# A change to a kernel

A Trainium2 kernel in Tile. Each change is traced through the code before it is run; then its result is given, and at the end why.

## The inputs

From the reference program:

~~~python
D_MODEL = 1024
BATCH = 1
SEQ = 256
DEPTH = 2
GRID_W = 64
CTX_LEN = 256
CHUNK = 64
N_MIXERS = 2
RET_HEADS = 4
RET_QK = D_MODEL
RET_V = 2 * D_MODEL
RET_DK = RET_QK // RET_HEADS
RET_DV = RET_V // RET_HEADS
RET_IN = 2 * RET_QK + 2 * RET_V
GLA_HEADS = 4
GLA_K = D_MODEL // 2
GLA_V = D_MODEL
GLA_DK = GLA_K // GLA_HEADS
GLA_DV = GLA_V // GLA_HEADS
GLA_GATE_RANK = 16
GLA_TAU = 16.0
GLA_IN = 2 * GLA_K + 2 * GLA_V + 2 * GLA_GATE_RANK
D_FF = ((8 * D_MODEL // 3 + 255) // 256) * 256
N_EXPERTS = 8
TOP_K = 2
D_FF_EXPERT = 7 * D_MODEL // 2
ROPE_BASE = 10000.0
EPS = 1e-6
N_RET = (DEPTH + 1) // 2
N_GLA = DEPTH // 2
kernel_name = 'hybrid_retention_gla_moe_prefix_dit'
_drawn_inputs = setup_inputs
def setup_inputs(seed: int = 0) -> dict:
    key = jax.random.key(seed)
    keys = iter(jax.random.split(key, 32))
    f32 = jnp.float32
    d = D_MODEL
    def nrm(shape, scale):
        return jax.random.normal(next(keys), shape, f32) * scale
    base_decay = jnp.log(-jnp.log1p(-(2.0 ** (-5.0 - jnp.arange(RET_HEADS, dtype=f32)))))
    return {
        'x': nrm((BATCH, SEQ, d), 1.0),
        'c': nrm((BATCH, d), 1.0),
        'ctx': nrm((BATCH, CTX_LEN, d), 1.0),
        'c_ctx': nrm((d,), 1.0),
        'ada_w': nrm((DEPTH, d, 6 * d), 0.5 * d ** -0.5),
        'ada_b': nrm((DEPTH, 6 * d), 0.02),
        'norm_mix_g': 1.0 + nrm((DEPTH, d), 0.02),
        'norm_ffn_g': 1.0 + nrm((DEPTH, d), 0.02),
        'final_g': 1.0 + nrm((d,), 0.02),
        'ret_w_in': nrm((N_RET, d, RET_IN), d ** -0.5),
        'ret_log_decay': base_decay[None, None, :] + nrm((N_RET, 2, RET_HEADS), 0.1),
        'ret_gn_w': 1.0 + nrm((N_RET, RET_V), 0.02),
        'ret_gn_b': nrm((N_RET, RET_V), 0.02),
        'ret_w_out': nrm((N_RET, RET_V, d), RET_V ** -0.5),
        'gla_w_in': nrm((N_GLA, d, GLA_IN), d ** -0.5),
        'gla_w_gate_up': nrm((N_GLA, 2, GLA_GATE_RANK, GLA_K), GLA_GATE_RANK ** -0.5),
        'gla_b_gate': nrm((N_GLA, 2, GLA_K), 0.1),
        'gla_norm_g': 1.0 + nrm((N_GLA, GLA_V), 0.02),
        'gla_w_out': nrm((N_GLA, GLA_V, d), GLA_V ** -0.5),
        'ffn_w_gate': nrm((N_RET, d, D_FF), d ** -0.5),
        'ffn_w_up': nrm((N_RET, d, D_FF), d ** -0.5),
        'ffn_w_down': nrm((N_RET, D_FF, d), D_FF ** -0.5),
        'moe_w_router': nrm((N_GLA, d, N_EXPERTS), d ** -0.5),
        'moe_w_gate': nrm((N_GLA, N_EXPERTS, d, D_FF_EXPERT), d ** -0.5),
        'moe_w_up': nrm((N_GLA, N_EXPERTS, d, D_FF_EXPERT), d ** -0.5),
        'moe_w_down': nrm((N_GLA, N_EXPERTS, D_FF_EXPERT, d), D_FF_EXPERT ** -0.5),
    }
def setup_inputs(seed=0):
    import zlib
    import numpy as np
    out = dict(_drawn_inputs(seed))
    spreads = {}
    factors = {'norm_mix_g': 3.826,
     'norm_ffn_g': 4.301,
     'final_g': 3.003,
     'ret_gn_w': 8.0,
     'ret_gn_b': 8.0,
     'gla_b_gate': 5.438,
     'gla_norm_g': 8.0}
    for name, (base, spread) in spreads.items():
        noise = np.random.default_rng([zlib.crc32(name.encode()), seed]).standard_normal(out[name].shape)
        drawn = base * np.exp(spread * noise) if base else spread * noise
        out[name] = jnp.asarray(drawn.astype(out[name].dtype))
    for name, factor in factors.items():
        out[name] = (out[name] * factor).astype(out[name].dtype)
    return out
~~~

## The kernel

This version passes the check below. Parts that the changes do not touch are left out, as marked.

~~~python
from contextlib import ExitStack
from itertools import chain, cycle
import concourse.bass as bass
import concourse.tile as tile
from concourse import mybir
from concourse._compat import with_exitstack
F32 = mybir.dt.float32
F32R = mybir.dt.float32r
AF = mybir.ActivationFunctionType
OP = mybir.AluOpType
P = 128
D = 1024
KT = D // P
# ... lines 14 to 16 left out
BUFS = {"raw": 4, "wlo": 3, "whi": 3}
STREAMS = ((0, slice(256, 512)), (1, slice(0, 256)))
@with_exitstack
def tile_hybrid(ctx: ExitStack, tc: tile.TileContext, a, out):
    nc = tc.nc
    cp = ctx.enter_context(tc.tile_pool(name="cp", bufs=1))
    wp = ctx.enter_context(tc.tile_pool(name="wp", bufs=3))
    state = {"pieces": 2}
    def held(ends=None):
        order = ExitStack()
        for ins in state.get("hold", ()) if ends is None else ends:
            order.enter_context(tc.issue_after(ins))
        return order
    def slot(kind, dt=F32R):
        where = next(state["plan"][kind]) if "plan" in state else "a"
# ... lines 32 to 36 left out
    def wraw(src, cuts=None):
        k = src.shape[1]
        v = slot("raw", F32)[:, :k * src.shape[2]].rearrange("p (k n) -> p k n", k=k)
        with held(state.get("queue", ())):
            for ns in cuts or (slice(0, src.shape[2]),):
                i = nc.sync.dma_start(v[:, :, ns], src[:, :, ns])
        if "queue" in state:
            state["queue"] = [i.ins]
        return v
    def wsplit(src, lo_engine=nc.vector, cuts=None):
        if state.get("ready"):
            return state["ready"].pop(0)
        raw = wraw(src, cuts)
        k, n = src.shape[1:]
        hi, lo = (slot(kind)[:, :k * n].rearrange("p (k n) -> p k n", k=k) for kind in ("whi", "wlo"))
        with held():
            step = k // state["pieces"]
            for ns in cuts or (slice(0, n),):
                for ks in (slice(i, i + step) for i in range(0, k, step)):
                    state["split"] = nc.scalar.copy(hi[:, ks, ns], raw[:, ks, ns])
                    state["lost"] = lo_engine.tensor_tensor(lo[:, ks, ns], raw[:, ks, ns], hi[:, ks, ns].bitcast(F32), OP.subtract)
        return hi, lo
    def rows(w, r0, nr, c0, ncol):
        return w[r0:r0 + nr, c0:c0 + ncol].rearrange("(k p) n -> p k n", p=P)
    def mm3(ps, lh, ll, rh, rl, first, last):
        nc.tensor.matmul(ps, lh, rh, start=first, stop=False)
        nc.tensor.matmul(ps, lh, rl, start=False, stop=False)
        nc.tensor.matmul(ps, ll, rh, start=False, stop=last)
    tp = ctx.enter_context(tc.tile_pool(name="tp", bufs=3))
    pro = ExitStack()
    pr = pro.enter_context(tc.tile_pool(name="pr", bufs=1, reuse_waits="tile"))
    tokens = [pr.tile([P, 2, D], F32, name=n) for n in ("tok_ctx", "tok_lat")]
    base = cp.tile([P, 257], F32, name="base")
    junk = pr.tile([P, D], F32, name="junk")
# ... lines 71 to 85 left out
    nc.scalar.dma_start(ld, a["ret_log_decay"][0].unsqueeze(0).to_broadcast([P, 2, 4]))
    ident = base[:, 0:128]
    fold = base[:, 128:256]
    one = cp.tile([P, 1], F32, name="one")
    nc.vector.memset(one, 1.0)
    ones = one.to_broadcast([P, P])
    inv = cp.tile([P, 1], F32, name="inv")
    nc.vector.memset(inv, 1.0 / D)
    epsc = cp.tile([P, 1], F32, name="epsc")
    nc.vector.memset(epsc, EPS)
    act = ExitStack()
    ap = act.enter_context(tc.tile_pool(name="ap", bufs=1, side="right", reuse_waits="tile"))
    xs = [ap.tile([P, KT, 256], F32, tag=f"x{i}", name=f"x{i}") for i in range(2)]
    hh = ap.tile([P, KT, NTOK], F32R, name="hh")
    hl = ap.tile([P, KT, NTOK], F32R, tag="hl", name="hl")
    vecT = cp.tile([P, 128], F32, name="vecT")
    wrt = cp.tile([P, KT, 8], F32, name="wrt")
    adabT = cp.tile([P, 96], F32, name="adabT")
    cT = cp.tile([P, KT, 32], F32, name="cT")
    nc.vector.memset(cT, 0.0)
    mods = [cp.tile([P, 48, 2], F32, name=f"mod{i}") for i in range(2)]
    def new_ps(name="ps", bufs=None, tag="ps"):
        return state["pp"].tile([P, 512], F32, tag=tag, name=name, bufs=bufs or state["banks"])
    def gain(layer, which, base_col, A=None, ks=slice(0, KT)):
        A = A or cp.tile([P, KT, 2], F32, name=f"A{layer}{which}")
        n = ks.stop - ks.start
        g = vecT[:, base_col + ks.start:base_col + ks.stop].unsqueeze(2).to_broadcast([P, n, 2])
        sc = mods[layer][:, which * 24 + 8 + ks.start:which * 24 + 8 + ks.stop, :]
        nc.vector.scalar_tensor_tensor(A[:, ks, :], sc, 1.0, g, OP.add, OP.mult)
        return A
    def ada_raw(layer, c, hf):
        return wraw(rows(a["ada_w"][layer], hf * 512, 512, c * 512, 512))
    def ada_cols(layer, c0, n):
        ada_flush()
        ps = new_ps("psada")
        raw = wraw(rows(a["ada_w"][layer], 0, D, c0, n))
        for k in range(KT):
            g = 32 * (k % 4)
            nc.tensor.matmul(ps[g:g + 32, :n], cT[:, k, :], raw[:, k, :], start=k < 4, stop=k >= 4)
        ada_end(layer, c0, n, ps)
    def ada_chunk(layer, c):
        ada_flush()
        ps = new_ps("psada")
        for hf in range(2):
            raw = (state.get("ada_raw") or [ada_raw(layer, c, hf)]).pop(0)
            for k in range(4):
                nc.tensor.matmul(ps[32 * k:32 * k + 32, :], cT[:, hf * 4 + k, :], raw[:, k, :],
                                 start=hf == 0, stop=hf == 1)
        ada_end(layer, c * 512, 512, ps)
    def ada_end(layer, c0, n, ps):
        part = tp.tile([P, NTOK], F32, tag="sq", bufs=2, name="part")[:, :n]
        nc.vector.transpose(part, ps[:, :n])
# ... lines 138 to 156 stand in the diff
            self.adder = nc.gpsimd
        def square(self, kt):
            if kt == 0:
                self.acc = tp.tile([P, 256], F32, tag="acc", name="acc", bufs=2)
            sq = self.acc if kt == 0 else tp.tile([P, 256], F32, tag="half", name="sq")
            self.squared = nc.scalar.activation(sq, xs[self.s][:, kt, :], AF.Square).ins
            if kt == KT - 1:
                self.sq = sq
            elif kt:
                self.adder.tensor_tensor(self.acc, self.acc, sq, OP.add)
        def stat(self):
            self.root(self.mean(), 1.0)
        def mean(self):
            ps = new_ps("psms")
            for i in range(2):
                for t in (self.acc, self.sq):
                    self.meant = nc.tensor.matmul(ps[:, i:i + 1], t[:, i * 128:i * 128 + 128], inv,
                                                  start=t is self.acc, stop=t is self.sq).ins
            return ps[:, 0:2]
        def root(self, mean, scale):
            w = tp.tile([P, 8], F32, tag="rs", name="rs", bufs=2)
            m, t, r, u = (w[:, 2 * i:2 * i + 2] for i in range(4))
            nc.vector.tensor_scalar(m, mean, scale, EPS, OP.mult, OP.add)
# ... lines 180 to 183 left out
            nc.vector.tensor_scalar(u, u, -0.5, 1.5, OP.mult, OP.add)
            nc.vector.tensor_tensor(r, r, u, OP.mult)
            dg = tp.tile([P, 256], F32, tag="half", name="dg")
# ... lines 187 to 190 left out
        def spread(self):
            ps = new_ps("psr")[:, 0:256]
            nc.tensor.matmul(ps, ones, self.dg, start=True, stop=True)
            self.r = tp.tile([P, 256], F32, tag="rstd", name="rstd", bufs=2)
            nc.scalar.copy(self.r, ps)
        def apply(self, *kts):
            s, sl = self.s, self.sl
            A = self.A() if callable(self.A) else self.A
            for kt in kts:
                tmp = tp.tile([P, 256], F32, tag="half", name="tmp")
                B = mods[self.layer][:, self.which * 24 + kt, s:s + 1]
                nc.vector.scalar_tensor_tensor(tmp, xs[s][:, kt, :], A[:, kt, s:s + 1], self.r, OP.mult, OP.mult)
                nc.scalar.activation(hh[:, kt, sl], tmp, AF.Identity, bias=B)
                nc.vector.scalar_tensor_tensor(hl[:, kt, sl], tmp, B, hh[:, kt, sl].bitcast(F32), OP.add, OP.subtract)
# ... lines 205 to 210 left out
    class Boundary:
        def __init__(self, layer, which, base_col, order):
            A = []
            def get():
                if not A:
                    A.append(gain(layer, which, base_col))
                return A[0]
            self.order = order
            self.first, self.second = (Norm(layer, which, get, st) for st in order)
# ... lines 220 to 240 left out
    def add_gated(mt, ps, layer, which, streams, off=0):
        for s, sl in streams:
            g = mods[layer][:, which * 24 + 16 + mt, s:s + 1]
            i = nc.vector.scalar_tensor_tensor(xs[s][:, mt, :], ps[:, sl.start - off:sl.stop - off], g, xs[s][:, mt, :],
                                               OP.mult, OP.add)
            state["added"] = i.ins
    with ExitStack() as ph:
        p0 = ExitStack()
        state["pp"] = p0.enter_context(tc.tile_pool(name="pp", bufs=8, space=bass.MemoryType.PSUM))
        state["banks"] = 8
        ps = new_ps("psv")
        nc.tensor.transpose(ps[:, :16], vec[0:16, :], ident[:16, :16])
        for s in range(2):
            nc.scalar.activation(cT[:, :, s], ps[:, 8 * s:8 * s + 8], AF.Silu)
        norms = []
        for st, t in zip(STREAMS[::-1], tokens):
            ss = tp.tile([P, 2], F32, tag="ss", name="ss", bufs=2)
# ... lines 258 to 260 left out
            norms[-1].root(ss, 1.0 / D)
# ... lines 262 to 269 left out
        def vectors():
            ps = new_ps("psv2")
            nc.tensor.transpose(ps[:, 128:224], adab, ident[:96, :96])
            nc.scalar.copy(adabT, ps[:, 128:224])
            nc.tensor.transpose(ps[:, 0:128], vec, ident)
            nc.scalar.copy(vecT, ps[:, 0:128])
        A = cp.tile([P, KT, 2], F32, name="A00")
        for n in norms:
            n.A = A
        def modulate(q):
            ada_flush()
            gain(0, 0, 16, A, slice(2 * q, 2 * q + 2))
# ... lines 282 to 291 left out
        retention(tc, nc, a, locals(), new_ps, wsplit, wraw, rows, mm3, add_gated, ada_chunk)
        edge2 = Boundary(1, 0, 24, STREAMS)
        ffn(tc, nc, a, locals(), new_ps, wsplit, rows, mm3, add_gated)
        tail = gla(tc, nc, a, locals(), new_ps, wsplit, rows, mm3, add_gated)
        moe(tc, nc, a, out, locals(), new_ps, wsplit, rows, mm3)
        act.close()
def run(steps):
    for _ in steps:
        pass
def weave(a, b, na, nb):
    i = j = 0
    a_on = b_on = True
    while a_on or b_on:
        if a_on and (not b_on or i * nb <= j * na):
            i += 1
            a_on = next(a, StopIteration) is not StopIteration
        else:
            j += 1
            b_on = next(b, StopIteration) is not StopIteration
def retention(tc, nc, a, env, new_ps, wsplit, wraw, rows, mm3, add_gated, ada_chunk):
    hh, hl, vecT, ident, cp, tp, epsc = (env[k] for k in ("hh", "hl", "vecT", "ident", "cp", "tp", "epsc"))
    w_in = a["ret_w_in"][0]
    w_out = a["ret_w_out"][0]
    with ExitStack() as ph:
# ... lines 316 to 318 left out
        def mask(h):
            tab = wraw(a["k_ret"])
            dm = rp.tile([P, 384], F32, tag="dm", name="dm")
            cm = rp.tile([P, 384], F32, tag="cm", name="cm")
            e = [tp.tile([P, NTOK], F32, tag="sq", bufs=2, name=f"e{i}")[:, :384] for i in range(2)]
# ... lines 324 to 328 left out
            nc.gpsimd.tensor_tensor(dm, e[0], e[1], OP.add)
            e = [tp.tile([P, NTOK], F32, tag="sq", bufs=2, name=f"x{i}")[:, :384] for i in range(2)]
# ... lines 331 to 334 left out
            nc.gpsimd.tensor_tensor(cm, e[0], e[1], OP.add)
# ... lines 336 to 340 left out
            nc.vector.tensor_sub(lo, src, hi.bitcast(F32))
        def pair(shape, tag):
            return [rp.tile([P] + shape, F32R, tag=tag + n, name=tag + n) for n in "hl"]
        def qk_proj(h):
            res = []
            for which, c0 in (("q", h * 256), ("k", 3072 + h * 256)):
                wh, wl = wsplit(rows(w_in, 0, D, c0, 256))
                th, tl = pair([2, NTOK], which)
                for dt in range(2):
                    ps = new_ps()
# ... lines 351 to 356 stand in the diff
                    src = ps[:, 256:512].rearrange("p (r c) -> p r c", r=4)
                    cos, sin = (rope[:, i, 0:4].unsqueeze(2) if dt == 0 else rope[:, i, 4:68].unsqueeze(1) for i in range(2))
                    cos, sin = (x.to_broadcast([P, 4, 64]) for x in (cos, sin))
                    nc.scalar.copy(sw[0:64], src[64:128])
                    nc.scalar.copy(sw[64:128], src[0:64])
                    nc.vector.tensor_tensor(t, src, cos, OP.mult)
                    nc.vector.tensor_tensor(sw, sw, sin, OP.mult)
                    nc.vector.tensor_tensor(t, t, sw, OP.add)
                    split(t, *(x[:, dt, 256:512].rearrange("p (r c) -> p r c", r=4) for x in (th, tl)))
                res.append((th, tl))
            return res
        def scores(q, k, dm, cm):
            pc, pl = pair([2, NTOK], "pc"), pair([2, 256], "pl")
            for jt in range(2):
                js = slice(jt * 128, jt * 128 + 128)
                m0 = 128 - 128 * jt
                for own, dst, ks, qs in ((cm, pc, js, slice(0, 512)),
                                         (None, pl, slice(256 + jt * 128, 384 + jt * 128), slice(256, 512))):
                    ps = new_ps()[:, 0:qs.stop - qs.start]
                    for dt in range(2):
                        mm3(ps, k[0][:, dt, ks], k[1][:, dt, ks], q[0][:, dt, qs], q[1][:, dt, qs], dt == 0, dt == 1)
                    t = tp.tile([P, NTOK], F32, tag="sq", bufs=2, name="t")[:, 0:qs.stop - qs.start]
                    nc.vector.tensor_tensor(t[:, 0:256], ps[:, 0:256], dm[:, m0:m0 + 256], OP.mult)
                    if own is not None:
                        nc.vector.tensor_tensor(t[:, 256:512], ps[:, 256:512], own[:, m0:m0 + 256], OP.mult)
                    split(t, dst[0][:, jt, :], dst[1][:, jt, :])
            return pc, pl
        def v_steps(h, v, n=2):
            pss = [new_ps() for _ in range(4)]
            step = KT // n
            for kt in range(KT):
                k = kt % step
                if k == 0:
                    wh, wl = wsplit(rows(w_in, kt * 128, step * 128, 4096 + h * 512, 512))
# ... lines 391 to 396 stand in the diff
        def new_v():
            return pair([4, 512], "v")
        def v_proj(h):
            v = new_v()
            for _ in v_steps(h, v):
                pass
            return v
        def pv(pc, pl, v):
            o = [rp.tile([P, 4, 256], F32, tag="o", name="o", bufs=2) for _ in range(2)]
            for tt in range(4):
# ... lines 407 to 410 left out
                for n, (ph, plo, j) in enumerate(src):
# ... lines 412 to 421 left out
                nc.vector.scalar_tensor_tensor(u, var, EPS, r, OP.add, OP.mult)
                nc.vector.tensor_tensor(u, u, r, OP.mult)
                nc.vector.tensor_scalar(u, u, -0.5, 1.5, OP.mult, OP.add)
                nc.vector.tensor_tensor(r, r, u, OP.mult)
                for n in range(2):
                    nc.vector.tensor_scalar(o[n][:, tt, :], ps[:, n * 256:n * 256 + 256], mv[:, 0:1], r,
                                            OP.subtract, OP.mult)
            return o
        def g_proj(h):
            g = [rp.tile([P, NTOK], F32, tag="g", name="g", bufs=4) for _ in range(4)]
            for hf in range(2):
                wh, wl = wsplit(rows(w_in, 0, D, 1024 + h * 512 + hf * 256, 256))
                for m in range(2):
                    ps = new_ps()
# ... lines 436 to 441 stand in the diff
            oh, ol = [], []
            for ft in range(4):
                ps = new_ps()
                fs = slice(ft % 2 * 128, ft % 2 * 128 + 128)
                for tt in range(4):
                    nc.tensor.transpose(ps[:, tt * 128:tt * 128 + 128], o[ft // 2][:, tt, fs], ident)
                u = tp.tile([P, NTOK], F32, tag="sq", bufs=2, name="u")
                i = h * 4 + ft
                nc.scalar.activation(u, ps, AF.Identity, bias=vecT[:, 64 + i:65 + i], scale=vecT[:, 48 + i:49 + i])
# ... lines 451 to 458 left out
        def out_proj(h, oh, ol):
            ws = [wsplit(rows(w_out, h * 512, 512, nh * 512, 512)) for nh in range(2)]
            parts = [STREAMS] if h < 3 else [STREAMS[1:], STREAMS[:1]]
            for n, part in enumerate(parts):
                cols = slice(min(sl.start for _, sl in part), max(sl.stop for _, sl in part))
                for mt in range(KT):
                    ps = new_ps()
                    ms = slice(mt % 4 * 128, mt % 4 * 128 + 128)
                    wh, wl = ws[mt // 4]
# ... lines 468 to 473 stand in the diff
        v = new_v()
        steps = v_steps(0, v, 4)
        for q in range(4):
            env["modulate"](q)
            next(steps)
            next(steps)
            if q < 3:
                env["ada_cols"](0, 256 * q + 256, 256)
                env["ada_cols"](0, 1280 + 256 * q, 256)
        for _ in steps:
            pass
        nc.sync.dma_start(rope, a["k_rope"])
        lg = rp.tile([P, 2, 4], F32, name="lg")
        nc.scalar.activation(lg, ld, AF.Exp)
        nc.vector.tensor_scalar(lg, lg, -1.0, None, OP.mult)
        lg256 = rp.tile([P, 2, 4], F32, name="lg256")
        nc.vector.tensor_scalar(lg256, lg, 256.0, None, OP.mult)
# ... lines 491 to 516 stand in the diff
    hh, hl, tp = (env[k] for k in ("hh", "hl", "tp"))
    wg, wu, wd = (a["ffn_w_" + n][0] for n in ("gate", "up", "down"))
    with ExitStack() as ph:
        fp = ph.enter_context(tc.tile_pool(name="fp", bufs=2, reuse_waits="tile"))
        nc.sync.dma_start(env["wrt"], a["moe_w_router"][0].rearrange("(k p) e -> p k e", p=P))
        def up(c):
            ws = [wsplit(rows(w, 0, D, c * 256, 256)) for w in (wg, wu)]
            ah = fp.tile([P, 2, NTOK], F32R, tag="ah", name="ah")
            al = fp.tile([P, 2, NTOK], F32R, tag="al", name="al")
            banks = [[new_ps(), new_ps()] for _ in range(2)]
            for part, cols in enumerate([slice(0, 256), slice(256, 512)] if c == 0 else [slice(0, 512)]):
                ts = [tp.tile([P, NTOK], F32, tag="sq", bufs=2, name="t")[:, cols] for _ in range(2)]
                for n, (wh, wl) in enumerate(ws):
                    for m in range(2):
                        ms = slice(m * 128, m * 128 + 128)
                        ps, t = banks[n][m][:, cols], ts[m]
# ... lines 533 to 538 stand in the diff
                            nc.scalar.activation(t, ps, AF.Silu)
                        else:
                            nc.vector.tensor_tensor(t, t, ps, OP.mult)
                            nc.scalar.copy(ah[:, m, cols], t)
                            nc.vector.tensor_sub(al[:, m, cols], t, ah[:, m, cols].bitcast(F32))
            return ah, al
        def down(cs, acts):
            ws = [wsplit(rows(wd, c * 256, 256, 0, D)) for c in cs]
            last = len(cs) > 1
            for n, part in enumerate([[st] for st in env["edge2"].order] if last else [STREAMS]):
                cols = slice(min(sl.start for _, sl in part), max(sl.stop for _, sl in part))
                for mt in range(KT):
                    ps = new_ps()
                    ms = slice(mt * 128, mt * 128 + 128)
                    k = 2 * len(cs)
                    for ft in range(k):
                        wh, wl = ws[ft // 2]
# ... lines 556 to 561 stand in the diff
        prev = None
        n = DFF // 256
        for c in range(n):
# ... lines 565 to 574 stand in the diff
    hh, hl, tp, vecT, ident, epsc = (env[k] for k in ("hh", "hl", "tp", "vecT", "ident", "epsc"))
    w_in, w_out = a["gla_w_in"][0], a["gla_w_out"][0]
    lat = slice(256, 512)
    H = 4
    with ExitStack() as ph:
        gp = ph.enter_context(tc.tile_pool(name="gp", bufs=1, reuse_waits="tile"))
        masks = gp.tile([P, 7, 128], mybir.dt.uint8, name="masks")
        q, kl, kc = (gp.tile([P, H, 256], F32, name=n) for n in ("q", "kl", "kc"))
        L = gp.tile([P, 2, H, 514], F32, name="L")
        b, c, sf, pb = L[:, 0, :, 257:513], L[:, 1, :, 257:513], L[:, 0, :, 1:257], L[:, 1, :, 0:256]
# ... lines 585 to 589 left out
        slot = env["slot"]("raw", F32)
# ... lines 591 to 595 left out
        for d in range(2):
            for g in (0, 32, 64):
                nc.gpsimd.dma_start(wup[g + 16 * d:g + 16 * d + 16, d, :], a["gla_w_gate_up"][0, d])
            nc.gpsimd.dma_start(wup[96:98, d, :], a["gla_b_gate"][0, d:d + 1, :].to_broadcast([2, 512]))
        def gates(cols, at):
            zs = []
            for d in range(2):
                own = L[:, d, :, at[d]:at[d] + 256]
                for p in range(2):
# ... lines 605 to 608 left out
                    zs.append((own[:, 2 * p:2 * p + 2], ps.rearrange("p (h n) -> p h n", h=2)))
                    nc.scalar.activation(*zs[-1], AF.Abs)
            for f, k in ((AF.Exp, dict(scale=-1.0)), (AF.Ln, dict(bias=1.0))):
                for d in range(2):
                    own = L[:, d, :, at[d]:at[d] + 256]
                    nc.scalar.activation(own, own, f, **k)
            for own, z in zs:
                nc.vector.scalar_tensor_tensor(own, z, 0.0, own, OP.min, OP.subtract)
        def k_proj(ws, dst, cols, after=None):
            for p, (wh, wl) in enumerate(ws):
                ps = new_ps()
                for m in range(2):
# ... lines 621 to 626 left out
                    yield
                nc.scalar.copy(dst[:, 2 * p:2 * p + 2, :].rearrange("p h t -> p (h t)"), ps)
        def q_proj(p):
            wh, wl = wsplit(rows(w_in, 0, D, p * 256, 256))
            ps = new_ps()
            for m in range(2):
# ... lines 633 to 636 left out
                yield
# ... lines 638 to 642 left out
        def scan(t, back):
            t = t[:, ::-1] if back else t
            nc.vector.tensor_tensor_scan(t, one, t, 0.0, OP.mult, OP.add)
# ... lines 646 to 649 left out
        def cumulate_context():
            for d, t in enumerate((sf, pb)):
# ... lines 652 to 654 left out
                yield
        def scores(p, res):
# ... lines 657 to 668 left out
            for lv, s in enumerate((128, 64, 32, 16, 8, 4, 2, 1)):
# ... lines 670 to 675 left out
                bm = B[:, :, :, 0, s - 1:s].to_broadcast([P, 2, n, s])
                cm = C[:, :, :, 1, 0:1].to_broadcast([P, 2, n, s])
# ... lines 678 to 683 left out
                yield
# ... lines 685 to 693 left out
                else:
                    nc.vector.copy_predicated(pd.rearrange("p h j t -> p (h j) t"),
                                              masks[:, lv - 1, :].unsqueeze(1).to_broadcast([P, 4, 128]),
# ... lines 697 to 699 left out
            if p == 0:
                yield from cumulate_context()
            yield
# ... lines 703 to 711 left out
        def v_proj(p, res):
# ... lines 713 to 716 left out
            pss = [new_ps() for _ in range(4)]
            for hf in range(2):
                wh, wl = wsplit(rows(w_in, hf * 512, 512, 2048 + p * 512, 512))
                for k in range(4):
# ... lines 721 to 724 left out
                    yield
            for tt in range(4):
                nc.scalar.copy(v[:, tt, :], pss[tt])
        def r_proj(p, res):
            r = rr[:, 4 * p:4 * p + 4, :]
            res.append(r)
            for hf in range(2):
                wh, wl = wsplit(rows(w_in, 0, D, 512 + p * 512 + hf * 256, 256))
                ps = new_ps()
                for m in range(2):
# ... lines 735 to 738 left out
                    yield
                nc.scalar.copy(r[:, 2 * hf:2 * hf + 2, :], ps.rearrange("p (m t) -> p m t", m=2))
        def pv(p, pd, po, pc, v):
            os = [t[:, 2 * p:2 * p + 2, :] for t in (q, kl)]
            ss = gc.tile([P, 4], F32, tag="ss", name="ss", bufs=2)
            for it in range(2):
                ps = new_ps()
                ts = slice(it * 128, it * 128 + 128)
                for h in range(2):
                    src = [(pc[:, h, jt, ts], jt) for jt in range(2)]
                    src += [((pd if jt == it else po)[:, h, jt, :], 2 + jt) for jt in range(2)]
                    for n, (l, j) in enumerate(src):
                        nc.tensor.matmul(ps[:, h * 256:h * 256 + 256], l, v[:, j, h * 256:h * 256 + 256],
                                         start=n == 0, stop=n == 3)
                for h in range(2):
                    nc.scalar.copy(os[it][:, h, :], ps[:, h * 256:h * 256 + 256])
                    sq = tp.tile([P, 256], F32, tag="half", name="sq")
# ... lines 756 to 758 left out
        def normed(os, ss):
# ... lines 760 to 762 left out
            nc.vector.tensor_scalar(ss, ss, 1.0 / 256.0, EPS, OP.mult, OP.add)
# ... lines 764 to 768 left out
            nc.vector.tensor_scalar(u, u, -0.5, 1.5, OP.mult, OP.add)
            nc.vector.tensor_tensor(r, r, u, OP.mult)
            for it in range(2):
                nc.vector.tensor_tensor(os[it], os[it], r[:, 2 * it:2 * it + 2].unsqueeze(2).to_broadcast([P, 2, 256]), OP.mult)
            return os
        def gated(p, o, r):
# ... lines 775 to 777 left out
            for h in range(2):
                ps = new_ps()
                u = tp.tile([P, NTOK], F32, tag="sq", bufs=2, name="u")
                for m in range(2):
# ... lines 782 to 786 left out
                    nc.vector.scalar_tensor_tensor(u[:, m * 256:m * 256 + 256], ps[:, m * 256:m * 256 + 256],
                                                   vecT[:, i:i + 1], r[:, ft, :], OP.mult, OP.mult)
# ... lines 789 to 792 left out
        def out_weights(p):
            return [wsplit(rows(w_out, p * 512, 512, nh * 512, 512)) for nh in range(2)]
        def out_proj(ws, oh, ol, then=None):
            if then:
                then(-1)
            for mt in range(KT):
# ... lines 799 to 806 left out
                yield
        wk = [wsplit(rows(w_in, 0, D, 1536 + p * 256, 256)) for p in range(2)]
        run(k_proj(wk, kl, lat, env["edge2"].after))
        wa = env["wraw"](rows(w_in, 0, D, 3072, 32))
        wh = gp.tile([P, 2048], F32R, tag="v", name="wa")
        wh, wl = (wh[:, i:i + 768].rearrange("p (k c n) -> p k c n", k=KT, c=3) for i in (0, 768))
        wa = wa.unsqueeze(2).to_broadcast([P, KT, 3, 32])
# ... lines 814 to 818 left out
        state = env["state"]
        state["hold"] = env["edge2"].second.ends
        with env["held"]():
            nc.scalar.copy(wuh, wup)
            nc.vector.scalar_tensor_tensor(wuh[64:98], wuh[64:98].bitcast(F32), env["base"][64:98, 256:257], wup[64:98],
                                           OP.mult, OP.add)
# ... lines 825 to 841 left out
        def context_gates():
            gates(slice(0, 256), (0, 1))
            yield
        weave(chain(q_proj(1), context_gates(), v_proj(0, v), r_proj(0, r)), scores(0, s0), 15, 11)
        level = scores(1, s1)
        next(level)
# ... lines 848 to 857 left out
        state["plan"] = {"raw": iter(state["spare"]), "wlo": cycle("a"), "whi": cycle("a")}
        state["ada_raw"] = [env["ada_raw"](1, 10, hf) for hf in range(2)]
        env["ada_chunk"](1, 10)
# ... lines 861 to 864 left out
def moe(tc, nc, a, out, env, new_ps, wsplit, rows, mm3):
    hh, ap, tp, ident, mods = (env[k] for k in ("hh", "ap", "tp", "ident", "mods"))
    xT = env["xs"][0]
    wrt = env["wrt"]
    E, FE, FC = 8, 3584, 512
# ... lines 870 to 874 left out
    with ExitStack() as ph:
        mp = ph.enter_context(tc.tile_pool(name="mp", bufs=1, reuse_waits="tile"))
        xp = ph.enter_context(tc.tile_pool(name="xp", bufs=2))
        env["state"]["more"] = mp
        km = mp.tile([P, 320], F32, name="km")
        xl = mp.tile([P, 2, D], F32, name="xl")
        g2b = mp.tile([P, D], F32, name="g2b")
        state = env["state"]
        nc.gpsimd.dma_start(km, a["k_moe"])
        upper, iota, tri = km[:, 0:128], km[:, 128:256], km[:, 256:320].rearrange("p (e f) -> p e f", e=E)
        one = env["ones"]
        up01, one01 = (mp.tile([P, P], F32R, name=n) for n in ("up01", "one01"))
        nc.gpsimd.tensor_copy(up01, upper)
        nc.gpsimd.tensor_copy(one01, one)
        A = env["gain"](1, 1, 40, mp.tile([P, KT, 2], F32, name="A11"))
        aw = mp.tile([P, KT, E], F32, name="aw")
        nc.vector.tensor_tensor(aw, wrt, A[:, :, 0:1].to_broadcast([P, KT, E]), OP.mult)
        w3 = mp.tile([P, 4, 2], F32, name="w3")
        def rstd(mean, scale=1.0):
            m, t, r, u = (w3[:, i, :] for i in range(4))
            nc.vector.tensor_scalar(m, mean, scale, EPS, OP.mult, OP.add)
            nc.scalar.activation(t, m, AF.Sqrt)
            nc.vector.reciprocal(r, t)
            nc.vector.tensor_tensor(u, m, r, OP.mult)
            nc.vector.tensor_tensor(u, u, r, OP.mult)
            nc.vector.tensor_scalar(u, u, -0.5, 1.5, OP.mult, OP.add)
            nc.vector.tensor_tensor(r, r, u, OP.mult)
            return r
        def spread_row(col, dst):
            ps = new_ps()
            for k in range(4):
                nc.tensor.matmul(ps[:, k * 128:k * 128 + 128], col(k).to_broadcast([P, P]), ident, start=True, stop=True)
            nc.scalar.copy(dst, ps if len(dst.shape) == 2 else ps.rearrange("p (a n) -> p a n", a=dst.shape[1]))
        us = [new_ps() for _ in range(2)]
# ... lines 909 to 913 left out
        th = mp.tile([P, 2, D], F32R, name="th")
        turned = []
        norm = env["Norm"](1, 1, A, STREAMS[0])
        norm.adder = nc.vector
        def turn_tokens(q):
            for tt in range(2):
# ... lines 920 to 922 left out
                turned.append(ps)
            return i.ins
        def keep_tokens(q):
            for tt, ps in enumerate(turned[2 * q:2 * q + 2]):
                (nc.scalar.copy if q else nc.vector.tensor_copy)(xl[:, tt, q * 512:q * 512 + 512], ps)
        cb = mp.tile([P, E], F32, name="cb")
        def then(mt):
            if mt < 0:
# ... lines 931 to 933 left out
                state["plan"]["raw"] = chain(["b", "b", "a", "a", "a"], 2 * start, cycle("abbbaaa"))
                state["ada_raw"] = [env["ada_raw"](1, 11, hf) for hf in range(2)]
                env["ada_chunk"](1, 11)
                ps = new_ps()
                for kt in range(KT):
                    nc.tensor.matmul(ps[:, 0:E], mods[1][:, 24 + kt, 0:1].to_broadcast([P, P]), wrt[:, kt, :],
                                     start=kt == 0, stop=kt == KT - 1)
                nc.scalar.copy(cb, ps[:, 0:E])
                ready.append(wsplit(rows(sel(wg, 0), 0, 512, 0, FC)))
            else:
                if mt == 0:
                    env["ada_flush"]()
                norm.square(mt)
            if mt == 5:
                turn_tokens(0)
                ready.append(wsplit(rows(sel(wg, 0), 512, 512, 0, FC), nc.gpsimd))
# ... lines 950 to 953 left out
        with env["held"]([norm.squared]):
            ready.append(wsplit(rows(sel(wu, 0), 0, 512, 0, FC), nc.gpsimd))
# ... lines 956 to 966 left out
        lg = mp.tile([P, 2, E], F32, name="lg")
        for tt in range(2):
            nc.vector.scalar_tensor_tensor(lg[:, tt, :], us[tt][:, 0:E], r[:, tt:tt + 1], cb, OP.mult, OP.add)
        tl = mp.tile([P, 2, D], F32R, name="tl")
        def normed(q):
            qs = slice(512 * q, 512 * q + 512)
            for tt in range(2):
                rt = r[:, tt:tt + 1]
                i = nc.scalar.activation(th[:, tt, qs], xl[:, tt, qs], AF.Copy, scale=rt)
                state["hold"] = [i.ins, nc.vector.scalar_tensor_tensor(tl[:, tt, qs], xl[:, tt, qs], rt,
                                                                       th[:, tt, qs].bitcast(F32), OP.mult, OP.subtract).ins]
        gt = mp.tile([P, 2, E, E], F32, name="gt")
        eq = mp.tile([P, 2, E, E], F32, name="eq")
        selm = mp.tile([P, 2, E], F32R, name="selm")
        left = mp.tile([P, 2, E], F32, name="left")
        gate = mp.tile([P, 2, E], F32, name="gate")
        mx = mp.tile([P, 2], F32, name="mx")
        other = lg.unsqueeze(2).to_broadcast([P, 2, E, E])
        mine = lg.unsqueeze(3).to_broadcast([P, 2, E, E])
        nc.vector.tensor_tensor(gt, other, mine, OP.is_gt)
        nc.vector.tensor_tensor(eq, other, mine, OP.is_equal)
        nc.vector.tensor_tensor(eq, eq, tri.unsqueeze(1).to_broadcast([P, 2, E, E]), OP.mult)
        nc.vector.tensor_tensor(gt, gt, eq, OP.add)
        nc.vector.tensor_reduce(left, gt, mybir.AxisListType.X, OP.add)
        chosen = nc.vector.tensor_scalar(selm, left, 1.5, None, OP.is_lt)
        nc.vector.tensor_scalar(left, left, 1.5, None, OP.is_gt)
# ... lines 993 to 995 left out
        pos = mp.tile([P, 2, E], F32, name="pos")
        ps = new_ps()
# ... lines 998 to 1000 left out
        nc.vector.scalar_tensor_tensor(pos, left, 4096.0, ps[:, 0:16].rearrange("p (t e) -> p t e", t=2), OP.mult, OP.add)
        cmax = mp.tile([1, 1], F32, name="cmax")
        cint = mp.tile([1, 1], mybir.dt.int32, name="cint")
# ... lines 1004 to 1006 left out
        def late_work():
# ... lines 1008 to 1010 left out
            nc.vector.tensor_reduce(cmax, ps[0:1, 0:8], mybir.AxisListType.X, OP.max)
            nc.vector.tensor_copy(cint, cmax)
            nc.vector.tensor_reduce(mx, lg, mybir.AxisListType.X, OP.max)
            nc.vector.tensor_tensor(gate, lg, mx.unsqueeze(2).to_broadcast([P, 2, E]), OP.subtract)
            nc.scalar.activation(gate, gate, AF.Exp)
            nc.vector.tensor_tensor(gate, gate, selm.bitcast(F32), OP.mult)
            nc.vector.tensor_reduce(mx, gate, mybir.AxisListType.X, OP.add)
            nc.vector.reciprocal(mx, mx)
            nc.vector.tensor_tensor(gate, gate, mx.unsqueeze(2).to_broadcast([P, 2, E]), OP.mult)
            for hf in range(2):
                spread_row(lambda k: mods[1][:, 40 + 4 * hf + k, 0:1], g2b[:, hf * 512:hf * 512 + 512])
        env["p0"].close()
        env["state"]["pp"] = ph.enter_context(tc.tile_pool(name="pm", bufs=8, space=bass.MemoryType.PSUM, reuse_waits="tile"))
# ... lines 1024 to 1026 left out
        def gather(p_col, g_col, n):
            w = n * 128
            odd = state["pair"] = 1 - state.get("pair", 0)
# ... lines 1030 to 1032 left out
            GT = GG[:, 4 * odd + 2:4 * odd + 2 + n, :].rearrange("p e (t s) -> p e t s", t=2)
# ... lines 1034 to 1039 left out
            def turned():
# ... lines 1041 to 1052 left out
            def piece(kt):
                ps = new_ps()[:, 0:w]
                ks = slice(kt * 128, kt * 128 + 128)
                for n, (src, tt) in enumerate(((th, 0), (th, 1), (tl, 0), (tl, 1))):
                    nc.tensor.matmul(ps, src[:, tt, ks], G[:, tt].rearrange("p e s -> p (e s)"), start=n == 0, stop=n == 3)
                t = tp.tile([P, 256], F32, tag="half", name="t")[:, 0:w]
                x, xlo = (v[:, kt].rearrange("p e s -> p (e s)") for v in (xh, xw))
                At, Bt = A[:, kt, 0:1], mods[1][:, 24 + kt, 0:1]
                nc.scalar.activation(x, ps, AF.Identity, bias=Bt, scale=At)
                nc.vector.tensor_scalar(t, ps, At, Bt, OP.mult, OP.add)
                nc.gpsimd.tensor_tensor(xlo, t, x.bitcast(F32), OP.subtract)
            pieces = [onehot] + [lambda kt=kt: piece(kt) for kt in range(KT)] + [turned]
# ... lines 1065 to 1067 left out
        def up(e, c, xh, xw, mid=()):
            pss = [new_ps(), new_ps()]
            t = tp.tile([P, NTOK], F32, tag="sq", bufs=2, name="t")
# ... lines 1071 to 1073 left out
            for w, ps in zip((wg, wu), pss):
                for hf in range(2):
                    wh, wl = wsplit(rows(sel(w, e), hf * 512, 512, c * FC, FC))
# ... lines 1077 to 1097 left out
        def down(e, c, ah, al, y, last=False, mid=None, between=None):
            for hf in range(2):
                cuts = [slice(0, 512), slice(512, 1024)] if last and hf else None
                wh, wl = wsplit(rows(sel(wd, e), c * FC + hf * 256, 256, 0, D), cuts=cuts)
# ... lines 1102 to 1109 left out
        def gated(y, gs, nh):
            t = tp.tile([P, NTOK], F32, tag="sq", bufs=2, name="t")
# ... lines 1112 to 1121 left out
        def scatter(GT, ys, tt, nh):
# ... lines 1123 to 1129 left out
            nc.vector.tensor_tensor(xl[:, tt, ns], xl[:, tt, ns], ps, OP.add)
        def new_y():
            return [new_ps("y", 2, "y") for _ in range(2)]
# ... lines 1133 to 1153 left out
        for n, (e, c) in enumerate(items):
            if n >= len(items) - 2:
                state["pieces"] = 2
            if e and e % 2 == 0 and c == 0:
                while todo:
# ... lines 1159 to 1165 left out
            else:
# ... lines 1167 to 1169 left out
                for _ in range(-(-len(todo) // max(1, NC - c)) if e or c > 3 else 0):
# ... lines 1171 to 1180 left out
        fg = [tp.tile([P, 256], F32, tag=tag, name="fg", bufs=2) for tag in ("acc", "rstd") for _ in range(2)]
        for i, t in enumerate(fg):
            nc.scalar.dma_start(t, a["final_g"][i * 256:i * 256 + 256].unsqueeze(0).to_broadcast([P, 256]))
        ss = mp.tile([P, 2, 2], F32, name="ss")
# ... lines 1185 to 1191 left out
        def finish(xf, o):
            nc.vector.tensor_tensor(ss[:, 0, :], ss[:, 0, :], ss[:, 1, :], OP.add)
            r = rstd(ss[:, 0, :], 1.0 / D)
            for tt in range(2):
                nc.vector.tensor_scalar(o[:, tt, 0:512], xf[:, tt, 0:512], r[:, tt:tt + 1], None, OP.mult)
                nc.scalar.activation(o[:, tt, 512:1024], xf[:, tt, 512:1024], AF.Copy, scale=r[:, tt:tt + 1])
                nc.sync.dma_start(out[0, tt * 128:tt * 128 + 128, :], o[:, tt, :])
        def pair():
            return [env["slot"]("raw", F32).rearrange("p (t n) -> p t n", t=2) for _ in range(2)]
# ... lines 1201 to 1206 left out
        _, _, gs, GT = ex[E - 1]
# ... lines 1208 to 1212 left out
        finish(xf, o)
# ... lines 1214 to 1217 left out
        with tc.If(many > 128):
            nc.vector.tensor_scalar(pos, pos, -128.0, None, OP.add)
            with tc.For_i(0, E, 1) as e:
# ... lines 1221 to 1232 left out
                for t in (pos, gate):
                    r = mp.tile([P, 2, E], F32, tag="rot", name="rot")
# ... lines 1235 to 1240 left out
            finish(xf, o)
_INS = ['x', 'c', 'ctx', 'c_ctx', 'ada_w', 'ada_b', 'norm_mix_g', 'norm_ffn_g', 'final_g',
# ... lines 1243 to 1246 left out
def constants():
# ... lines 1248 to 1274 left out
    for n, w in enumerate((64, 32, 16, 8, 4, 2, 1)):
        lvl[:, n] = (j // (2 * w) == i // (2 * w)) & (j // w != i // w)
    return {"k_moe": km, "k_lvl": lvl.reshape(P, 896), "k_base": base, "k_rope": rope, "k_ret": tab}
def kernel(**inputs):
# ... lines 1279 to 1283 left out
    for name, v in {**{n: inputs[n] for n in _INS}, **constants()}.items():
        v = np.ascontiguousarray(v)
        arrays[f"in_{name}_dram"] = v
        args[name] = nc.dram_tensor(f"in_{name}_dram", v.shape, mybir.dt.from_np(v.dtype), kind="ExternalInput").ap()
# ... lines 1288 to 1292 left out
~~~

## The check

Each version is built for the chip and then run in the instruction-level simulator with its race detector on. The run must end, and the outputs must be finite and agree with the reference within bounds. A version can fail by a data race, a semaphore race, a deadlock, NaN or inf, wrong values, a read of memory that it has not written, or a refusal by the build. The simulator fills memory that was never written with NaN and refuses most reads of bytes that still belong to an earlier tile. Tile gives a tile its slot at its first write; tiles of one tag take their slots in the order in which the code first writes them, while other ready work may be reordered; a deadlock over slots is found when the kernel is built.

## Change 1, to the kernel above

~~~diff
--- before.py
+++ after.py
@@ -138,19 +138,64 @@
         k = n // 32
         rows2 = tp.tile([P, 16, 2], F32, tag="rows2", name="rows2", bufs=1)[:, :k, :]
         nc.vector.tensor_copy(rows2, part.rearrange("p (j r) -> p j r", r=32)[:, :, 0:2])
-        def finish():
-            ps2 = new_ps("psada2")[:, :2 * k]
-            nc.tensor.matmul(ps2, fold, rows2.rearrange("p j s -> p (j s)"), start=True, stop=True)
-            r, k4 = c0 // 128, n // 128
-            own = ps2.rearrange("p (m q s) -> p m q s", q=4, s=2)
-            for q in range(4):
-                qs = slice(32 * q, 32 * q + 32)
-                b = adabT[qs, layer * 48 + r:layer * 48 + r + k4].unsqueeze(2).to_broadcast([32, k4, 2])
-                nc.vector.tensor_tensor(mods[layer][qs, r:r + k4, :], own[qs, :, q, :], b, OP.add)
-        state["ada"] = finish
+        state["ada"] = lambda: ada_fold(layer, c0, rows2)
+    def ada_fold(layer, c0, rows2, streams=2):
+        k = rows2.shape[1]
+        ps = new_ps("psada2")[:, :2 * k].rearrange("p (j s) -> p j s", s=2)[:, :, :streams]
+        nc.tensor.matmul(ps, fold, rows2[:, :, :streams], start=True, stop=True)
+        r, k4 = c0 // 128, k // 4
+        own = ps.rearrange("p (m q) s -> p m q s", q=4)
+        for q in range(4):
+            qs = slice(32 * q, 32 * q + 32)
+            b = adabT[qs, layer * 48 + r:layer * 48 + r + k4].unsqueeze(2).to_broadcast([32, k4, streams])
+            nc.vector.tensor_tensor(mods[layer][qs, r:r + k4, :streams], own[qs, :, q, :], b, OP.add)
     def ada_flush():
         if state.get("ada"):
             state.pop("ada")()
+    def ada_units(units):
+        def load(layer, c0, streams):
+            return wraw(rows(a["ada_w"][layer], 0, D, c0, 256))
+        raw = load(*units[0])
+        yield 5
+        for n, (layer, c0, streams) in enumerate(units):
+            sums = [tp.tile([P, 256], F32, tag="acc", name="sum", bufs=2) for _ in range(streams)]
+            for k in range(KT):
+                for s, t in enumerate(sums):
+                    w = cT[:, k, s:s + 1]
+                    if k == 0:
+                        nc.vector.tensor_scalar(t, raw[:, k, :], w, None, OP.mult)
+                    else:
+                        nc.vector.scalar_tensor_tensor(t, raw[:, k, :], w, t, OP.mult, OP.add)
+                if k % 4 == 4 - 1 and k < KT - 1:
+                    yield 2.5
+            if n < len(units) - 1:
+                raw = load(*units[n + 1])
+            yield 2.5
+            if n % 2 == 0:
+                rows2 = tp.tile([P, 16, 2], F32, tag="rows2", name="rows2", bufs=1)
+            for s, t in enumerate(sums):
+                b = tp.tile([P, 256], F32, tag="half", name="turned")
+                nc.vector.transpose(b, t)
+                nc.vector.tensor_reduce(rows2[:, n % 2 * 8:n % 2 * 8 + 8, s], b.rearrange("p (j r) -> p j r", r=32),
+                                        mybir.AxisListType.X, OP.add)
+            if n % 2:
+                yield 8
+                ada_fold(layer, c0 - 256, rows2, streams)
+            state["left"] -= 1
+            yield 3
+    def ada_plan(layer, chunks, both):
+        units = [(layer, c * 512 + i, 2 if c < both else 1) for c in chunks for i in (0, 256)]
+        state["left"] = len(units)
+        state["steps"] = ada_units(units)
+        state["due"] = next(state["steps"])
+    def ada_beat(time):
+        if state.get("left"):
+            state["due"] -= time
+            while state["left"] and state["due"] <= 0:
+                state["due"] += next(state["steps"])
+    def ada_until(left):
+        while state["left"] > left:
+            state["due"] = next(state["steps"])
     class Norm:
         def __init__(self, layer, which, A, stream):
             self.layer, self.which, self.A, (self.s, self.sl) = layer, which, A, stream
@@ -351,6 +396,7 @@
                     ms = slice(dt * 128, dt * 128 + 128)
                     for kt in range(KT):
                         mm3(ps, wh[:, kt, ms], wl[:, kt, ms], hh[:, kt, :], hl[:, kt, :], kt == 0, kt == KT - 1)
+                    env["ada_beat"](5.12)
                     split(ps[:, 0:256], th[:, dt, 0:256], tl[:, dt, 0:256])
                     t = tp.tile([P, NTOK], F32, tag="sq", bufs=2, name="t")
                     t, sw = (t[:, i:i + 256].rearrange("p (r c) -> p r c", r=4) for i in (0, 256))
@@ -391,6 +437,7 @@
                 for tt in range(4):
                     ts = slice(tt * 128, tt * 128 + 128)
                     mm3(pss[tt], hh[:, kt, ts], hl[:, kt, ts], wh[:, k, :], wl[:, k, :], kt == 0, kt == KT - 1)
+                env["ada_beat"](2.56)
                 yield
             for tt in range(4):
                 split(pss[tt], v[0][:, tt, :], v[1][:, tt, :])
@@ -436,6 +483,7 @@
                     ms = slice(m * 128, m * 128 + 128)
                     for kt in range(KT):
                         mm3(ps, wh[:, kt, ms], wl[:, kt, ms], hh[:, kt, :], hl[:, kt, :], kt == 0, kt == KT - 1)
+                    env["ada_beat"](5.12)
                     nc.scalar.activation(g[hf * 2 + m], ps, AF.Silu)
             return g
         def gated(h, o, g):
@@ -468,6 +516,7 @@
                     for ft in range(4):
                         mm3(ps[:, cols], wh[:, ft, ms], wl[:, ft, ms], oh[ft][:, cols],
                             ol[ft][:, cols.start // 128:cols.stop // 128, :], ft == 0, ft == 3)
+                    env["ada_beat"](2.56)
                     add_gated(mt, ps, 0, 0, part)
                     if h == 3:
                         env["edge"].before(n, mt)
@@ -491,26 +540,24 @@
         dm, cm = mask(0)
         qT, kT = qk_proj(0)
         pc, pl = scores(qT, kT, dm, cm)
-        ada_chunk(0, 4)
+        env["ada_plan"](0, (4, 5, 6, 7, 8, 9, 10, 11), 12)
         for h in range(4):
             if h < 3:
                 g = g_proj(h)
                 o = pv(pc, pl, v)
-                ada_chunk(0, (5, 9, 7)[h])
                 dm, cm = mask(h + 1)
                 qT, kT = qk_proj(h + 1)
                 oh, ol = gated(h, o, g)
                 v = v_proj(h + 1)
-                ada_chunk(0, (8, 6, 10)[h])
                 pc, pl = scores(qT, kT, dm, cm)
-                env["ada_flush"]()
+                if h == 0:
+                    env["ada_until"](12)
                 out_proj(h, oh, ol)
             else:
                 o = pv(pc, pl, v)
                 g = g_proj(h)
-                ada_chunk(0, 11)
                 oh, ol = gated(h, o, g)
-                env["ada_flush"]()
+                env["ada_until"](0)
                 out_proj(h, oh, ol)
 def ffn(tc, nc, a, env, new_ps, wsplit, rows, mm3, add_gated):
     ada_chunk = env["ada_chunk"]
@@ -533,6 +580,7 @@
                         for kt in range(KT):
                             mm3(ps, wh[:, kt, ms], wl[:, kt, ms], hh[:, kt, cols], hl[:, kt, cols],
                                 kt == 0, kt == KT - 1)
+                        env["ada_beat"](5.12)
                         if c == 0 and part == 0:
                             env["edge"].after(2 * n + m)
                         if n == 0:
@@ -556,6 +604,7 @@
                         ah, al = acts[ft // 2]
                         mm3(ps[:, cols], wh[:, ft % 2, ms], wl[:, ft % 2, ms], ah[:, ft % 2, cols], al[:, ft % 2, cols],
                             ft == 0, ft == k - 1)
+                    env["ada_beat"](1.28)
                     add_gated(mt, ps, 0, 1, part)
                     if last:
                         env["edge2"].before(n, mt)
@@ -565,10 +614,10 @@
             cur = up(c)
             if prev is not None and c < n - 1:
                 down([c - 1], [prev])
-            if c < 10:
-                ada_chunk(1, c)
+            if c == 0:
+                env["ada_plan"](1, range(10), 4)
             if c == n - 1:
-                env["ada_flush"]()
+                env["ada_until"](0)
                 down([c - 1, c], [prev, cur])
             prev = cur
 def gla(tc, nc, a, env, new_ps, wsplit, rows, mm3, add_gated):
~~~

### Trace

1. Hunks in order.
 - (a) `ada_end` now defers to `ada_fold(layer, c0, rows2)`. `ada_fold` takes `streams` and touches one `ps` bank, `rows2`, `adabT` and `mods`. New `ada_units` uses tags raw, acc (2 slots), half (3) and rows2 (1). New `ada_plan`, `ada_beat` and `ada_until` use `state["left"]`, `state["steps"]` and `state["due"]`.
 - (b) Beats of 5.12 in `qk_proj` and `g_proj`, 2.56 in `v_steps` and in the retention `out_proj`.
 - (c) The retention loop loses its `ada_chunk` and `ada_flush` calls. It gains `ada_plan(0, (4..11), 12)`, `ada_until(12)` and `ada_until(0)`.
 - (d) Beats of 5.12 in ffn `up` and 1.28 in `down`.
 - (e) ffn: `ada_plan(1, range(10), 4)` after `up(0)`, and `ada_until(0)` at c = 10.

2. Fold algebra, old path. `ps` has 2k columns, k = n/32. For n = 512, k = 16, and the view is [128,16,2]. Splitting j into (m q) with q = 4 gives m = 4, and `own[qs, :, q, :]` is [32,4,2], equal to the shape of `b` and of `mods[layer][qs, r:r + k4, :streams]`. For n = 256, k = 8 and k4 = 2. This is the old addressing under new names. It closes.

3. Does the vector path compute the same sum? `t[p, col]` gathers over k of `raw[p, k, col] * cT[p, k, s]`. After 32×32 block transposes, `b[32q+c, 32j+r] = t[32q+r, 32j+c]`. The reduce over r gives, on partition 32q+c, quadrant q's sum for column 32j+c. The old `part` held on the same partition the value from PSUM row 32q+s, a sum over quarter q of the k-tiles instead of over the partitions of quadrant q. Both partitions of the full sum are completed by `fold`, which adds the quadrants. The even unit fills j 0..7, the odd unit 8..15, and the fold uses `c0 - 256`, the chunk's start. The values agree up to rounding.

4. Operand legality. `w = cT[:, k, s:s + 1]` is a [128,1] fp32 SBUF scalar. `raw`, `t` and the scalar start at partition 0, so the quadrant hang of the Trainium skill's VectorE page does not arise. The reduce writes SBUF with step 2. With streams = 1 the matmul output is [128,16,1] with step 2 inside one bank; PSUM accepts a strided fp32 output at a speed cost. One matmul with start and stop both true clears and overwrites, so nothing stale is added. Legal.

5. Slots. For streams = 2, both acc slots are filled at k = 0 and released after the unit's transposes, before the next `sums` is written. Can `Norm.square` claim acc in the middle of a unit? The calls `env["edge"].before` sit in the h = 3 `out_proj`, after `ada_until(0)`. The ffn plan starts after `up(0)`, where `edge.after` runs. `edge2.before` runs in the last `down`, after the second `ada_until(0)`. rows2 has one slot: an even unit writes it, the odd unit fills and folds it, and no `ada_chunk` falls between. No cycle is visible.

6. Raw slots. One modulation load lives across about 2.5 + 2.5 units of beat time beside weight loads, with 10.24 per `qk_proj` weight. It occupies one of four slots. Its readers depend only on its DMA, `cT` and acc, so three slots remain for the weights. `slot` is partly left out, but no circular wait shows.

7. PSUM. `v_steps` holds 4 banks and ffn `up` holds 4. A fold inside a beat takes a fifth of 8. It closes.

8. Counters. Layer 0: 8 chunks × 2 = 16 units. `ada_until(12)` stops after units 0..3, and unit 3 folds before `state["left"] -= 1`. So chunks 4 and 5, columns 2048..3071, are in `mods[0]` columns 16..23 before `add_gated` of `out_proj(0)` reads them. All 16 are done before the h = 3 `out_proj`. The beats inside `v_steps(0, v, 4)` come before any plan, and `state.get("left")` is then None, which skips them. The generator yields 3 after the last decrement, so `next` never runs off its end.

9. Pending deferred fold. The last `ada_cols` is at q = 2, and `modulate(3)` calls `ada_flush`. Removing the first `ada_chunk(0, 4)` strands nothing. The last ffn chunk formerly deferred is now folded inside the generator.

10. Layer 1: `2 if c < both else 1` with both = 4. Chunks 0..3 write both streams of `mods[1]` columns 0..15. Chunks 4..9 write `[..., :1]` only, that is, columns 16..39 of stream 0. `mods[1][:, 16:40, 1]` loses its only printed writer. Chunks 10 and 11 still go through `ada_chunk` with both streams, columns 40..47. Which reads touch the missing half?
 - The edge2 gain, `gain(1, 0, 24)`, reads columns 8..15, both streams: written.
 - The MoE reads of `mods[1][:, 24 + kt, 0:1]` and `At` use stream 0: written. The GLA gate lines are left out; that projection covers the latents.
 - `A = env["gain"](1, 1, 40, mp.tile([P, KT, 2], F32, name="A11"))` gives `sc = mods[1][:, 32:40, :]`, with no stream slice. Columns 32..39 are chunks 8 and 9, written for stream 0 only.

11. Is the second half initialised elsewhere? `mods = [cp.tile([P, 48, 2], F32, name=f"mod{i}") for i in range(2)]` has no memset beside it, whereas `cT` gets `nc.vector.memset(cT, 0.0)`. Within the printed lines only `ada_fold` writes `mods`. The old code wrote both streams of every chunk and needed no initial value. `cp` is the first pool and stays open, so these bytes are fresh and hold the simulator's NaN fill.

12. Effect. `scalar_tensor_tensor(A[:, ks, :], sc, 1.0, g, OP.add, OP.mult)` reads 8 unwritten words per partition and computes (NaN + 1)·g into `A11[:, :, 1]`. Later printed uses are `A[:, :, 0:1]`, `A[:, kt, 0:1]` and the norm of `STREAMS[0]`, with s = 0. The output need not be polluted, but the instruction itself reads never-written memory, which the check counts as a failure. Every schedule meets it.

13. Weighing. Arithmetic, slots, banks and counters close for both plans. The one certain fault is the two-stream read in the MoE `gain` after chunks 8 and 9 stopped writing stream 1. The run should stop at this read of unwritten bytes; it could be labelled as NaN on the way instead. It would pass only if a line not printed fills `mods[1]`.

Verdict before the run: it reads memory that it has not written, or goes out of bounds (chance of passing: 8 in 100).

### Result

The version read memory that it had not written, or went out of bounds.

~~~text
RuntimeError: Attempt to read data for sbuf tensor mod1_105 (id: 24) accessed memory that's partially uninitialized
~~~

## Trying a fix

Steps 10 to 12 found this fault: `mod1_105` is `mods[1]`, named `mod1`, and "partially uninitialized" matches the MoE `gain` reading both streams of columns 32 to 39. A repair must confine that `gain` to stream 0, the only stream used afterwards; a memset would merely hide it.

~~~diff
--- before.py
+++ after.py
@@ -107,10 +107,10 @@
     def new_ps(name="ps", bufs=None, tag="ps"):
         return state["pp"].tile([P, 512], F32, tag=tag, name=name, bufs=bufs or state["banks"])
-    def gain(layer, which, base_col, A=None, ks=slice(0, KT)):
+    def gain(layer, which, base_col, A=None, ks=slice(0, KT), streams=2):
         A = A or cp.tile([P, KT, 2], F32, name=f"A{layer}{which}")
         n = ks.stop - ks.start
-        g = vecT[:, base_col + ks.start:base_col + ks.stop].unsqueeze(2).to_broadcast([P, n, 2])
-        sc = mods[layer][:, which * 24 + 8 + ks.start:which * 24 + 8 + ks.stop, :]
-        nc.vector.scalar_tensor_tensor(A[:, ks, :], sc, 1.0, g, OP.add, OP.mult)
+        g = vecT[:, base_col + ks.start:base_col + ks.stop].unsqueeze(2).to_broadcast([P, n, streams])
+        sc = mods[layer][:, which * 24 + 8 + ks.start:which * 24 + 8 + ks.stop, :streams]
+        nc.vector.scalar_tensor_tensor(A[:, ks, :streams], sc, 1.0, g, OP.add, OP.mult)
         return A
     def ada_raw(layer, c, hf):
@@ -936,5 +936,5 @@
         nc.gpsimd.tensor_copy(up01, upper)
         nc.gpsimd.tensor_copy(one01, one)
-        A = env["gain"](1, 1, 40, mp.tile([P, KT, 2], F32, name="A11"))
+        A = env["gain"](1, 1, 40, mp.tile([P, KT, 2], F32, name="A11"), streams=1)
         aw = mp.tile([P, KT, E], F32, name="aw")
         nc.vector.tensor_tensor(aw, wrt, A[:, :, 0:1].to_broadcast([P, KT, E]), OP.mult)
~~~

The MoE `gain` now reads only `mods[1][:, 32:40, :1]`, which chunks 8 and 9 write, while the other calls keep two streams. No tile, slot or byte count changes. `A11[:, :, 1]` stays unwritten, but every printed use takes stream 0. The remaining risk is a left-out line reading stream 1 of `A11` or of the GLA gate, or a later fault that the stopped run hid; both look unlikely. Chance of passing: 86 in 100.

The patched version passed the check.

The run confirms the cause and shows no later fault behind it; the patched version was not run on a chip. The patch cures the fault: the read of unwritten words is gone, with no added order, and the change keeps all it set out to do. `A11[:, :, 1]` now stays unwritten. That no left-out line reads it, or stream 1 of the GLA gate, was a guess when the try was made, and the pass bears it out for the lines that the run executed. Confining the `gain` was not the only repair, as the try's "must" has it: writing both streams of chunks 8 and 9 again would also remove this read of unwritten words, but would take back part of the change.

## Why change 1 failed

The rule that decides the case comes from the check: a VectorE instruction may not read SBUF bytes that nothing has written, even when its result for them goes unused. By the printed uses a chip would only put garbage into a column that nobody consumes, so only the checker objects (not run on a chip). Before the change, `ada_chunk(1, c)` wrote both streams, which protected the unsliced read.

The trace in hindsight. The forecast before the first run was right, and by the real cause. Step 10 decided it, by setting the stream-0-only columns 16 to 39 against the unsliced read of columns 32 to 39.

Step 6 is false: a modulation load does not live "across about 2.5 + 2.5 units of beat time". The first waits 5 + 2.5 = 7.5. One issued in an even unit waits 2.5 + 3 + 2.5 = 8, and one issued in an odd unit 2.5 + 8 + 3 + 2.5 = 16.

Step 8 is inexact on `ada_until(12)`. The beats of `g_proj(0)`, `qk_proj(1)` and `v_proj(1)` add up to 61.44, by which time units 0 to 4 are finished and `state["left"]` is 11, so the call finds nothing to do rather than stopping after unit 3. Chunks 4 and 5 are still folded before `out_proj(0)`.

The slot conclusion of step 6 rests partly on left-out lines of `slot`, and that of step 5 on left-out lines of `Boundary`. The patched version keeps that code and passes, so the check finds no deadlock there. The first result also settles step 13's doubt: no unprinted line had filled the bytes in question before the read, and the failure is reported as a read rather than as NaN.

To carry over. When a change stops producing part of a tensor that has no initial value, list every read of that tensor, including those inside shared helpers that slice its full last dimension, and check each against the columns and streams still written.
